# A change to a kernel

A Trainium2 kernel in Tile for eight cores. Each change is traced through the code before it is run; then its result is given, and at the end why.

## The inputs

From the reference program:

~~~python
D_MODEL = 1024
BATCH = 1
SEQ = 512
DEPTH = 1
RET_HEADS = 4
RET_DK = 128
RET_DV = D_MODEL // RET_HEADS
GDN_HEADS = 4
GDN_DK = 128
GDN_DV = D_MODEL // GDN_HEADS
CHUNK = 64
CONV_K = 4
N_GROUPS = 4
EXPERTS_PER_GROUP = 4
TOP_K = 2
D_FF_EXPERT = 512
ROPE_BASE = 10000.0
NORM_EPS = 1e-6
L2_EPS = 1e-6
N_MOD = 6
RET_QK = RET_HEADS * RET_DK
RET_V = RET_HEADS * RET_DV
GDN_QK = GDN_HEADS * GDN_DK
GDN_V = GDN_HEADS * GDN_DV
IN_WIDTHS = (RET_QK, RET_QK, RET_V, RET_V, GDN_QK, GDN_QK, GDN_V, GDN_V, GDN_HEADS, GDN_HEADS, D_MODEL, D_MODEL)
D_IN = sum(IN_WIDTHS)
F32 = jnp.float32
kernel_name = 'hybrid_retention_gdn_hmoe_block'
_drawn_inputs = setup_float32
def setup_float32(seed: int = 0) -> dict:
    key = jax.random.key(0)
    ks = jax.random.split(key, 20)
    L, G, E, F = DEPTH, N_GROUPS, EXPERTS_PER_GROUP, D_FF_EXPERT
    def nrm(k, shape, scale):
        return jax.random.normal(k, shape, F32) * scale
    dt = jnp.exp(jax.random.uniform(ks[8], (L, GDN_HEADS), F32, math.log(1e-3), math.log(1e-1)))
    return {
        'x': nrm(ks[0], (BATCH, SEQ, D_MODEL), 1.0),
        'c': nrm(ks[1], (BATCH, D_MODEL), 1.0),
        'mod_w': nrm(ks[2], (L, D_MODEL, N_MOD * D_MODEL), 0.5 * D_MODEL ** -0.5),
        'mod_b': nrm(ks[3], (L, N_MOD * D_MODEL), 0.02),
        'norm_mix_w': 1.0 + nrm(ks[4], (L, D_MODEL), 0.02),
        'w_in': nrm(ks[5], (L, D_MODEL, D_IN), D_MODEL ** -0.5),
        'gdn_conv_w': nrm(ks[6], (L, CONV_K, 2 * GDN_QK + GDN_V), CONV_K ** -0.5),
        'gdn_a_log': jnp.log(jax.random.uniform(ks[7], (L, GDN_HEADS), F32, 1.0, 16.0)),
        'gdn_dt_bias': dt + jnp.log(-jnp.expm1(-dt)),
        'gdn_norm_w': 1.0 + nrm(ks[9], (L, GDN_DV), 0.02),
        'w_out': nrm(ks[10], (L, D_MODEL, D_MODEL), D_MODEL ** -0.5),
        'norm_ffn_w': 1.0 + nrm(ks[11], (L, D_MODEL), 0.02),
        'w_group': nrm(ks[12], (L, D_MODEL, G), D_MODEL ** -0.5),
        'b_group': nrm(ks[13], (L, G), 0.01),
        'w_router': nrm(ks[14], (L, D_MODEL, G * E), D_MODEL ** -0.5),
        'b_router': nrm(ks[15], (L, G, E), 0.01),
        'w_gate': nrm(ks[16], (L, G, E, D_MODEL, F), D_MODEL ** -0.5),
        'w_up': nrm(ks[17], (L, G, E, D_MODEL, F), D_MODEL ** -0.5),
        'w_down': nrm(ks[18], (L, G, E, F, D_MODEL), F ** -0.5),
        'norm_out_w': 1.0 + nrm(ks[19], (D_MODEL,), 0.02),
    }
def setup_float32(seed=0):
    import zlib
    import numpy as np
    out = dict(_drawn_inputs(seed))
    spreads = {}
    factors = {'mod_b': 2.874,
     'norm_mix_w': 6.74,
     'gdn_norm_w': 8.0,
     'norm_ffn_w': 5.133,
     'b_group': 8.0,
     'b_router': 56.727,
     'norm_out_w': 7.823}
    for name, (base, spread) in spreads.items():
        noise = np.random.default_rng([zlib.crc32(name.encode()), seed]).standard_normal(out[name].shape)
        drawn = base * np.exp(spread * noise) if base else spread * noise
        out[name] = jnp.asarray(drawn.astype(out[name].dtype))
    for name, factor in factors.items():
        out[name] = (out[name] * factor).astype(out[name].dtype)
    return out
def setup_inputs():
    return {k: jnp.asarray(v).astype(jnp.bfloat16) for k, v in setup_float32(0).items()}
~~~

## The kernel

This version passes the check below. Parts that the changes do not touch are left out, as marked.

~~~python
import ml_dtypes
import numpy as np
import concourse.tile as tile
from concourse import mybir, bass
from concourse.kernels.custom_comms.mesh import (
    tile_mesh_allgather_device,
    tile_mesh_alltoall_device,
)
BF = mybir.dt.bfloat16
F32 = mybir.dt.float32
F16 = mybir.dt.float16
AF = mybir.ActivationFunctionType
ALU = mybir.AluOpType
AX = mybir.AxisListType
G8 = [list(range(8))]
T, D, DT = 512, 1024, 8
EPS = 1e-6
RS = 2.0 ** -6
NEG = -1e30
LN10 = float(np.log(1024.0))
OFF = dict(rq=0, rk=512, rv=1024, rg=2048, gq=3072, gk=3584, gv=4096, gz=5120, ga=6144, gb=6148, gta=6152, gtb=7176)
def input_shard_spec():
    c = ("core_a", "core_b", "hbm")
    return {
        "c": (None, c),
        "mod_w": (None, c, None),
        "w_gate": (None, None, None, None, None),
    }
def _tables():
    k = np.arange(128)
    perm = np.zeros((128, 128))
    perm[(k + 64) % 128, k] = 1.0
    i, j = k[None, :], k[:, None]
    bd = ((i // 16) == (j // 16)).astype(np.float64)
    half = 64
    invf = (1.0 / (np.float32(10000.0) ** (np.arange(half, dtype=np.float32) / np.float32(half)))).astype(np.float32)
    ang = (np.arange(T, dtype=np.float32)[:, None] * invf[None, :]).astype(np.float32).astype(np.float64)
    cos = np.tile(np.cos(ang).T, (2, 1))
    sin = np.concatenate([-np.sin(ang).T, np.sin(ang).T], 0)
    x = np.arange(T)[None, :]
    dm = []
    for h in range(4):
# ... lines 43 to 45 left out
    t["f16"] = np.concatenate([np.eye(128), perm, bd, 1.0 - bd, np.tile(1.0 + k[None, :], (128, 1))], 1).astype(np.float16)
# ... lines 47 to 56 left out
def kernel(tc, ins, outs):
    nc = tc.nc
    SP = nc.sync
    tabs = {n: nc.inline_tensor(a, name="tab_" + n) for n, a in _tables().items()}
    cm = tc.tile_pool(name="const", bufs=1)
    cp = cm.__enter__()
    ent = [cm]
    def pool(name, bufs=1, space=None):
        kw = {} if space is None else dict(space=space)
        m = tc.tile_pool(name=name, bufs=bufs, **kw)
        p = m.__enter__()
        ent.append(m)
        return p
    p1m = tc.tile_pool(name="ph1", bufs=1)
    p1 = p1m.__enter__()
    p0m = tc.tile_pool(name="ph0", bufs=1)
# ... lines 73 to 75 left out
    def tl(shape, dt, name):
        return cur[0].tile(shape, dt, name=name)
    PP = pool("psp", 2, bass.MemoryType.PSUM)
    PG = pool("psg", 4, bass.MemoryType.PSUM)
    PS = pool("pss", 2, bass.MemoryType.PSUM)
    def mm(out, lhsT, rhs, start=True, stop=True):
        return nc.tensor.matmul(out, lhsT, rhs, start=start, stop=stop)
    def pp0():
        return PP.tile([128, 512], F32, name="pp")
    def pg0():
        return PG.tile([128, 512], F32, name="pg")
    def psm0():
        return PS.tile([128, 512], F32, name="pss")
    alc = [pp0, pg0, psm0]
    def pp():
        return alc[0]()
    def pg():
        return alc[1]()
    def psm():
        return alc[2]()
    ET = mybir.EngineType
    def warm(n, w=512):
        p = psm()
        for i in range(n):
            mm(p[:, 0:w], wz[:, 0:128], wz[:].unsqueeze(1).to_broadcast([128, w // 128, 128]))
    order = tc.manual_schedule(engines={ET.Activation, ET.SP, ET.PE, ET.DVE})
    order.__enter__()
# ... lines 103 to 105 left out
    xs = p0.tile([128, 4, D], BF, name="xs")
# ... lines 107 to 111 left out
    nc.gpsimd.dma_start(out=c16[:, 0:128], in_=tabs["f16"][:, 0:128])
    id16, perm, bd1, nbd1, iota = (c16[:, q * 128:(q + 1) * 128] for q in range(5))
    mw = p1.tile([128, 6144], BF, name="mw")
    SP.dma_start(out=mw[:, 0:2048], in_=ins["mod_w"][0, :, 0:2048])
# ... lines 116 to 128 left out
    W = {}
    def wload(n, perv):
        t = pw_[0].tile([128, DT, 128], BF, name="w_" + n)
        off = (pid * 128 + OFF[n]) if perv else (hid * 128 + OFF[n])
        SP.dma_start(out=t[:], in_=ins["w_in"][0, :, bass.ds(SP.snap(off), 128)].rearrange("(a p) c -> p a c", p=128))
        W[n] = t
    wload("gk", False)
    wab = tl([128, DT, 8], BF, "wab")
    SP.dma_start(out=wab[:], in_=ins["w_in"][0, :, 6144:6152].rearrange("(a p) c -> p a c", p=128))
    dtb = tl([128, 8], BF, "dtb")
    nc.gpsimd.memset(dtb[:], 0.0)
    nc.gpsimd.dma_start(out=dtb[:, 0:4], in_=ins["gdn_dt_bias"][0:1, :].to_broadcast([128, 4]))
    alg = tl([128, 4], BF, "alg")
    nc.gpsimd.dma_start(out=alg[:], in_=ins["gdn_a_log"][0:1, :].to_broadcast([128, 4]))
    ohh = tl([128, 4], F32, "ohh")
    SP.dma_start(out=ohh[:], in_=tabs["oh"][bass.ds(hid, 1), :].to_broadcast([128, 4]))
    cw = ins["gdn_conv_w"]
    crow = tl([12, 128], BF, "crow")
    for i, off in ((0, hid * 128), (1, hid * 128 + 512), (2, pid * 128 + 1024)):
        SP.dma_start(out=crow[4 * i:4 * i + 4, :], in_=cw[0, :, bass.ds(SP.snap(off), 128)])
    wload("gq", False)
    wload("gv", True)
    c32 = tl([128, 384], F32, "c32")
    SP.dma_start(out=c32[:], in_=tabs["f32"][:, :])
    id32, triu, pairm = (c32[:, q * 128:(q + 1) * 128] for q in range(3))
    wload("gz", True)
    wload("gtb", True)
    epst = tl([128, 1], F32, "epst")
    nc.vector.memset(epst[:], EPS)
# ... lines 158 to 164 left out
    e0 = tl([128, 1], F32, "e0")
    nc.vector.tensor_scalar(e0[:], ccol[:], -80.0, None, op0=ALU.max)
    nc.scalar.activation(e0[:], e0[:], AF.Exp, scale=-1.0)
    nc.vector.tensor_scalar(e0[:], e0[:], 1.0, None, op0=ALU.add)
    nc.vector.reciprocal(e0[:], e0[:])
    sc = tl([128, 1], F16, "sc")
    nc.vector.tensor_mul(sc[:], e0[:], ccol[:])
    def modsend(lo, n, nm):
        pm = psm()
        for q in range(n):
            mm(pm[:, q:q + 1], mw[:, (lo + q) * 128:(lo + q + 1) * 128], sc[:])
        part = cp.tile([128, n], F32, name="mp" + nm)
        nc.scalar.activation(part[:], pm[:, 0:n], AF.Copy)
        allp = cp.tile([128, 8, n], F32, name="ma" + nm)
        tile_mesh_allgather_device(tc, allp[:], part[:], "R p f -> S p R f", replica_groups=G8)
        return allp
    def modrecv(allp, lo, n, nm):
        m = cp.tile([128, n], F32, name="mod" + nm)
        nc.vector.tensor_reduce(out=m[:], in_=allp[:].rearrange("p r f -> p f r"), axis=AX.X, op=ALU.add)
        nc.vector.tensor_add(m[:], m[:], vcol[:, lo:lo + n])
        return m
    cur[0] = p1
    ss = tl([128, 4], F32, "ss")
    sqj = p0.tile([128, D], BF, name="sqj")
    sqk = p0.tile([128, D], BF, name="sqk")
    xh = p0.tile([128, 4, D], F16, name="xh")
    rstd = tl([128, 4], F32, "rstd")
    ssx = tl([128, 2], F32, "ssx")
    def ssq3():
        nc.scalar.activation(sqj[:, 0:512], xs[:, 3, 0:512], AF.Square, accum_out=ssx[:, 0:1])
        nc.vector.scalar_tensor_tensor(sqk[:, 0:512], xs[:, 3, 512:1024], 1.0, xs[:, 3, 512:1024], op0=ALU.mult, op1=ALU.mult, accum_out=ssx[:, 1:2])
        nc.vector.tensor_add(ss[:, 3:4], ssx[:, 0:1], ssx[:, 1:2])
    def ssq(i):
        if i % 2 == 0:
            nc.scalar.activation(sqj[:], xs[:, i, :], AF.Square, accum_out=ss[:, i:i + 1])
        else:
            nc.vector.scalar_tensor_tensor(sqk[:], xs[:, i, :], 1.0, xs[:, i, :], op0=ALU.mult, op1=ALU.mult, accum_out=ss[:, i:i + 1])
    def xnorm(i):
        nc.scalar.activation(rstd[:, i:i + 2], ss[:, i:i + 2], AF.Ln, scale=1.0 / D, bias=epst[:])
        nc.scalar.activation(rstd[:, i:i + 2], rstd[:, i:i + 2], AF.Exp, scale=-0.5)
        for u in (i, i + 1):
            nc.vector.tensor_scalar(xh[:, u, :], xs[:, u, :], rstd[:, u:u + 1], None, op0=ALU.mult)
    warm(10)
    ssq(0)
    mra = modsend(0, 16, "a")
# ... lines 210 to 212 left out
    ssq3()
    warm(18)
    nc.scalar.activation(rstd[:, 2:4], ss[:, 2:4], AF.Ln, scale=1.0 / D, bias=epst[:])
    nc.scalar.activation(rstd[:, 2:4], rstd[:, 2:4], AF.Exp, scale=-0.5)
    m1 = cp.tile([128, 16], F32, name="moda")
    nc.vector.tensor_reduce(out=m1[:], in_=mra[:].rearrange("p r f -> p f r"), axis=AX.X, op=ALU.add)
    for u in (2, 3):
        nc.vector.tensor_scalar(xh[:, u, :], xs[:, u, :], rstd[:, u:u + 1], None, op0=ALU.mult)
    pv = psm()
    pvb = pv[:].bitcast(BF)
    nc.tensor.transpose(pvb[:, 0:73], vrow[0:73, :], idbf[0:73, 0:73])
    vcol = cp.tile([128, 73], F32, name="vcol")
    nc.scalar.activation(vcol[:], pvb[:, 0:73], AF.Copy)
    gnw = vcol[:, 72:73]
    vNO = cp.tile([128, 4, 64, 2], BF, name="vNO")
    nc.gpsimd.tensor_copy(vNO[:], vcol[:, 64:72].rearrange("p (h q) -> p q h", q=4).unsqueeze(2).to_broadcast([128, 4, 64, 2]))
    nc.vector.tensor_add(m1[:], m1[:], vcol[:, 0:16])
    amod = tl([128, 8], F32, "amod")
    nc.vector.scalar_tensor_tensor(amod[:], m1[:, 8:16], 1.0, vcol[:, 48:56], op0=ALU.add, op1=ALU.mult)
    xmT = tl([128, DT, T], F16, "xmT")
    for d2 in range(4):
        px = pg()
# ... lines 235 to 238 left out
        for q in range(2):
            d = 2 * d2 + q
            if d % 2 == 0 or d == 7:
                nc.vector.tensor_scalar(xmT[:, d, :], pxv[:, q * 512:(q + 1) * 512], amod[:, d:d + 1], m1[:, d:d + 1], op0=ALU.mult, op1=ALU.add)
            else:
                nc.scalar.activation(xmT[:, d, :], pxv[:, q * 512:(q + 1) * 512], AF.Identity, scale=amod[:, d:d + 1], bias=m1[:, d:d + 1])
    p0m.__exit__(None, None, None)
    p3m = tc.tile_pool(name="ph3", bufs=1)
    pw_[0] = p3m.__enter__()
    cur[0] = cp
    wload("rk", False)
    wload("rq", False)
    rope = cp.tile([128, 2, 512], F16, name="rope")
    SP.dma_start(out=rope[:], in_=tabs["rope"][:, :].rearrange("p (a t) -> p a t", a=2))
    cos, sin = rope[:, 0, :], rope[:, 1, :]
    wload("rg", True)
    wload("gta", True)
    wload("rv", True)
    dmh = tl([128, T], F16, "dmh")
    SP.dma_start(out=dmh[:], in_=tabs["dm"][bass.ds(SP.snap(hid * 128), 128), :])
# ... lines 259 to 261 left out
    SP.dma_start(out=xo[:], in_=ins["x"][0, bass.ds(SP.snap(pid * 64), 64), :])
    wo = tl([128, DT, D], BF, "wo")
    for q in range(4):
        SP.dma_start(out=wo[:, 2 * q:2 * q + 2, :], in_=ins["w_out"][0, q * 256:(q + 1) * 256, :].rearrange("(a p) c -> p a c", p=128))
    wrb = tl([128, DT, 20], BF, "wrb")
    SP.dma_start(out=wrb[:, :, 0:4], in_=ins["w_group"][0].rearrange("(a p) c -> p a c", p=128))
    SP.dma_start(out=wrb[:, :, 4:20], in_=ins["w_router"][0].rearrange("(a p) c -> p a c", p=128))
    brb = tl([64, 20], BF, "brb")
    SP.dma_start(out=brb[:, 0:4], in_=ins["b_group"][0:1, :].to_broadcast([64, 4]))
    SP.dma_start(out=brb[:, 4:20], in_=ins["b_router"][0].rearrange("g e -> (g e)").unsqueeze(0).to_broadcast([64, 16]))
    wg, wu, wd = [], [], []
    for e in range(2):
        ge, ee = SP.snap(hid), SP.snap(jid * 2 + e)
        for lst, nm in ((wg, "w_gate"), (wu, "w_up")):
            t = tl([128, DT, 512], BF, f"{nm}{e}")
            for q in range(4):
                SP.dma_start(out=t[:, 2 * q:2 * q + 2, :], in_=ins[nm][0, bass.ds(ge, 1), bass.ds(ee, 1), q * 256:(q + 1) * 256, :].rearrange("g e (a p) f -> p (g e a) f", p=128))
# ... lines 279 to 286 left out
    def mkdiag(a):
        for i in range(4):
            nc.vector.tensor_scalar(diag[:, a, i, :], id16[:], ccv[:, a * 4 + i:a * 4 + i + 1], None, op0=ALU.mult)
    def projh(n, p, hf):
        for k in range(4 * hf, 4 * hf + 4):
            mm(p[:], W[n][:, k, :], xmT[:, k, :], start=(k == 0), stop=(k == DT - 1))
    def projT(n):
        p = pp()
        projh(n, p, 0)
        projh(n, p, 1)
        return p
# ... lines 298 to 302 left out
    def conv(a, n):
        cpz = pp()
        for i in range(4):
            mm(cpz[:], diag[:, a, i, :], raws[n][:, 1 + i:1 + i + T], start=(i == 0), stop=(i == 3))
        return cpz
# ... lines 308 to 311 left out
    for n in range(4):
        for k in range(DT):
            mm(pab[:, n * 8:(n + 1) * 8], xmT[:, k, n * 128:(n + 1) * 128], wab[:, k, :], start=(k == 0), stop=(k == DT - 1))
    xab = tl([128, 4, 8], F32, "xab")
    nc.vector.tensor_tensor(xab[:], pab[:, 0:32].rearrange("p (n e) -> p n e", e=8), dtb[:].unsqueeze(1).to_broadcast([128, 4, 8]), op=ALU.add)
    nc.vector.tensor_tensor(xab[:], xab[:], sg8[:].unsqueeze(1).to_broadcast([128, 4, 8]), op=ALU.mult)
    xabs = tl([128, 4, 8], F32, "xabs")
    nc.vector.scalar_tensor_tensor(xabs[:], xab[:], -1.0, xab[:], op0=ALU.mult, op1=ALU.max)
# ... lines 320 to 326 left out
    nc.vector.tensor_mul(ea[:], ea[:], ohh[:])
    nc.vector.tensor_scalar(ea[:], ea[:], -1.0, None, op0=ALU.mult)
    nohh = tl([128, 4], F32, "nohh")
    nc.vector.tensor_scalar(nohh[:], ohh[:], -1.0, None, op0=ALU.mult)
    sp = tl([128, 4, 8], F32, "sp")
    spa = tl([128, 4, 8], F32, "spa")
    ld = tl([128, 4], F32, "ld")
    lb = tl([128, 4], F32, "lb")
    nc.vector.scalar_tensor_tensor(sp[:], xab[:], 0.0, lnl[:], op0=ALU.max, op1=ALU.add)
    nc.vector.tensor_tensor(spa[:, :, 0:4], sp[:, :, 0:4], ea[:].unsqueeze(1).to_broadcast([128, 4, 4]), op=ALU.mult)
    nc.vector.tensor_reduce(out=ld[:], in_=spa[:, :, 0:4], axis=AX.X, op=ALU.add)
    nc.vector.tensor_tensor(spa[:, :, 4:8], sp[:, :, 4:8], nohh[:].unsqueeze(1).to_broadcast([128, 4, 4]), op=ALU.mult)
    nc.vector.tensor_reduce(out=lb[:], in_=spa[:, :, 4:8], axis=AX.X, op=ALU.add)
    nc.vector.tensor_copy(raws["gq"][:, 4:], p[:])
    pgc = psm()
# ... lines 342 to 351 left out
    cK = tl([128, 4], F32, "cK")
    nc.vector.tensor_scalar(cK[:], g[:, 0:4], -1.0, None, op0=ALU.mult)
    nc.vector.tensor_sub(cols[:, 1, :], g[:, 4:8], g[:, 0:4])
    nc.vector.tensor_copy(cols[:, 2, :], lb[:])
# ... lines 356 to 367 left out
    for n in range(4):
        s = slice(n * 128, (n + 1) * 128)
        mm(pRA[:, s], cols[:, 0, n:n + 1].to_broadcast([128, 128]), id32[:], True, False)
        mm(pRA[:, s], idbf[:], mst[:], False, True)
    pqs = pg()
    mm(pqs[:], onesb[:], qsq[:])
# ... lines 374 to 388 left out
    U = tl([128, T], F16, "U")
# ... lines 390 to 394 left out
    for n in range(4):
        s = slice(n * 128, (n + 1) * 128)
        mm(pRQ2[:, s], g[:, n:n + 1].to_broadcast([128, 128]), id32[:], True, False)
        mm(pRQ2[:, s], idbf[:], mca[:], False, True)
    pt = pg()
    ptv = pt[:].bitcast(F16)
# ... lines 401 to 403 left out
    r4 = lambda t: t.rearrange("p (n t) -> p n t", n=4)
    b4 = lambda t: t.unsqueeze(1).to_broadcast([128, 4, 128])
    Ub = tl([128, T], F16, "Ub")
    nc.vector.tensor_tensor(r4(Ub[:]), r4(U[:]), b4(bd1), op=ALU.mult)
# ... lines 408 to 416 left out
    def bc4(col):
        return col.unsqueeze(2).to_broadcast([128, 4, 128])
    id4 = b4(id16)
    def prod(l, r):
        p = pg()
        for n in range(4):
            s = slice(n * 128, (n + 1) * 128)
            mm(p[:, s], l[:, s], r[:, s])
        return p
    def ev(p, name, eng):
        t = tl([128, T], F16, name)
        if eng == "a":
            nc.scalar.activation(t[:], p[:], AF.Copy)
        else:
            nc.vector.tensor_copy(t[:], p[:])
        return t
    def evadd(p, o, name):
        t = tl([128, T], F16, name)
        nc.vector.tensor_tensor(t[:], p[:], o[:], op=ALU.add)
        return t
    IU = tl([128, T], F16, "IU")
    nc.gpsimd.tensor_tensor(r4(IU[:]), r4(Ub[:]), id4, op=ALU.add)
    eI = tl([128, 4, 128], F16, "eI")
    nc.gpsimd.tensor_tensor(eI[:], id4, bc4(ecol[:, 3, :]), op=ALU.mult)
    ro = {}
    fs = {}
    def f_rope(n, hf):
        if hf == 0:
            fs[n] = pp()
        projh(n, fs[n], hf)
        if hf == 1:
            r = tl([128, T], F16, "rr")
            nc.scalar.activation(r[:], fs[n][:], AF.Copy, scale=1.0 if n == "rk" else 128.0 ** -0.5 * RS)
            fs[n + "r"] = r
    def f_rope2(n):
        r = fs[n + "r"]
        p2 = pp()
        mm(p2[:], perm[:], r[:])
        t1 = tl([128, T], F16, "t1")
        nc.vector.tensor_mul(t1[:], r[:], cos[:])
        t2 = tl([128, T], F16, "t2")
        nc.vector.tensor_tensor(t2[:], p2[:], sin[:], op=ALU.mult)
        o = tl([128, T], F16, "ro" + n)
        nc.vector.tensor_add(o[:], t1[:], t2[:])
        ro[n] = o
    rv = tl([128, 4, 128], F16, "rv")
    def f_rv(hf):
        if hf == 0:
            fs["rv"] = pp()
        pv2 = fs["rv"]
        for i in (2 * hf, 2 * hf + 1):
            for k in range(DT):
                mm(pv2[:, i * 128:(i + 1) * 128], xmT[:, k, i * 128:(i + 1) * 128], W["rv"][:, k, :], start=(k == 0), stop=(k == DT - 1))
        if hf == 1:
            nc.scalar.activation(rv[:], pv2[:].rearrange("p (n t) -> p n t", n=4), AF.Copy)
    sd = []
    def f_score(J):
        w = T - 128 * J
        ps = pp()
        mm(ps[:, 0:w], ro["rk"][:, J * 128:(J + 1) * 128], ro["rq"][:, J * 128:])
        t = tl([128, w], F16, f"sd{J}")
        nc.vector.tensor_tensor(t[:], ps[:, 0:w], dmh[:, 0:w], op=ALU.mult)
        sd.append(t)
    def f_por():
        por = psm()
        for J in range(4):
            mm(por[:, J * 128:], rv[:, J, :], sd[J][:], start=(J == 0), stop=(J == 3))
        fs["por"] = por
    def f_gate(n, nm, hf):
# ... lines 486 to 488 left out
        if hf == 1:
# ... lines 490 to 493 left out
            else:
                nc.scalar.activation(z[:], fs[n][:], AF.Tanh, scale=0.5)
                gg = tl([128, T], F16, "gg" + nm)
                nc.vector.scalar_tensor_tensor(gg[:], z[:], 1.0, fs["z" + nm][:], op0=ALU.add, op1=ALU.mult)
                fs["gg" + nm] = gg
    pays, recs = {}, {}
    def stats(p, nm):
        pay = tl([128, 8, 96], F32, "pay" + nm)
        pays[nm] = pay
        sq = ksq if nm == "B" else qsq
        nc.scalar.activation(sq[:], p[:], AF.Square)
        pq = pg()
        mm(pq[:], onesb[:], sq[:])
        return pq
    def stats2(pq, nm):
        nc.scalar.activation(pays[nm][:, :, 32:96], pq[:].rearrange("p (s t) -> p s t", s=8), AF.Copy)
    def send(p, gg, scal, nm):
        nc.vector.scalar_tensor_tensor(pays[nm][:].bitcast(F16)[:, :, 0:64], p[:].rearrange("p (s t) -> p s t", s=8), scal, gg[:].rearrange("p (s t) -> p s t", s=8), op0=ALU.mult, op1=ALU.mult)
        rec = cp.tile([128, 8, 96], F32, name="rec" + nm)
        tile_mesh_alltoall_device(tc, rec[:], pays[nm][:], replica_groups=G8)
        return rec
    def f_set6():
        nc.scalar.preload_act_table_set("natural_log_exp_and_others")
    def f_mod():
        fs["mrb"] = modsend(16, 32, "b")
# ... lines 519 to 529 left out
    def fill(n=1):
        for _ in range(n):
            if fills:
                fills.pop(0)()
# ... lines 534 to 536 left out
    for n in range(4):
        mm(pRQ[:, n * 128:(n + 1) * 128], g[:, n:n + 1].to_broadcast([128, 128]), id32[:])
    eq = tl([128, T], F16, "eq")
    nc.scalar.activation(eq[:], pRQ[:], AF.Exp)
# ... lines 541 to 563 left out
    XDT = evadd(prod(V8, P2T), P2T, "XDT")
# ... lines 565 to 570 left out
    YT = ev(prod(Wf, XDT), "YT", "v")
    Y = ev(pY, "Y", "a")
    nc.vector.tensor_tensor(kv[:, :, 0:128], ktm, bc4(ecol[:, 0, :]), op=ALU.mult)
    IYT = tl([128, T], F16, "IYT")
    nc.gpsimd.tensor_tensor(r4(IYT[:]), r4(YT[:]), id4, op=ALU.add)
    fill()
    pY2 = prod(YT, Y)
# ... lines 578 to 585 left out
    Z = tl([128, 4, 256], F16, "Z")
# ... lines 587 to 592 left out
    QT = evadd(prod(Y4, Q1T), Q1T, "QT")
    fill()
    WU = tl([128, 4, 256], F16, "WU")
# ... lines 596 to 611 left out
    S = tl([128, 4, 128], F16, "S")
# ... lines 613 to 618 left out
    MT = tl([128, 4, 128], F16, "MT")
    nc.vector.scalar_tensor_tensor(MT[:, 1:3, :], pM[:, 128:384].rearrange("p (n t) -> p n t", n=2), -1.0, eI[:, 1:3, :], op0=ALU.mult, op1=ALU.add)
    qg = tl([128, T], F16, "qg")
    nc.vector.tensor_mul(qg[:], qh[:], eq[:])
# ... lines 623 to 628 left out
    for n in (2, 3):
        pS = pg()
        mm(pS[:, 0:128], kg[:, n - 1, :], WU[:, n - 1, 128:256], True, False)
        mm(pS[:, 0:128], MT[:, n - 1, :], S[:, n - 1, :], False, True)
        nc.vector.tensor_copy(S[:, n, :], pS[:, 0:128])
        if n == 2:
# ... lines 635 to 638 left out
    for n in (1, 2, 3):
        s = slice(n * 128, (n + 1) * 128)
        mm(pvn[:, s], QT[:, s], Z[:, n, 128:256], True, False)
        mm(pvn[:, s], wTn[:, s], S[:, n, :], False, True)
    nc.vector.tensor_copy(vn[:, 1:4, :], pvn[:, 128:512].rearrange("p (n t) -> p n t", n=3))
    fill()
    po = pg()
    for n in range(4):
        s = slice(n * 128, (n + 1) * 128)
        v = WU[:, 0, 128:256] if n == 0 else vn[:, n, :]
        if n > 0:
            mm(po[:, s], S[:, n, :], qg[:, s], True, False)
        mm(po[:, s], v, qk[:, s], n == 0, True)
    def rfac1(rec, nm):
        sv = rec[:, :, 32:96].rearrange("p (h j) t -> p h j t", j=2)
        r = cp.tile([128, 4, 64], F32, name="rf" + nm)
        nc.vector.tensor_tensor(r[:], sv[:, :, 0, :], sv[:, :, 1, :], op=ALU.add)
        return r
    rhs_ = {}
    def rfac2(r, eps, sc2, nm):
        epr = cp.tile([128, 1], F32, name="epr" + nm)
        nc.gpsimd.memset(epr[:], 256.0 * eps * sc2)
        nc.scalar.activation(r[:], r[:], AF.Ln, scale=sc2, bias=epr[:])
        rh = cp.tile([128, 4, 64], F16, name="rh" + nm)
        nc.scalar.activation(rh[:], r[:], AF.Exp, scale=-0.5)
        rhs_[nm] = rh
    def rfac3(rec, nm):
        m = cp.tile([128, 8, 64], F16, name="mf" + nm)
        nc.vector.tensor_tensor(m[:].rearrange("p (h j) t -> p h j t", j=2), rec[:].bitcast(F16)[:, :, 0:64].rearrange("p (h j) t -> p h j t", j=2), rhs_[nm][:].unsqueeze(2).to_broadcast([128, 4, 2, 64]), op=ALU.mult)
        return m
    nwh = tl([128, 1], F32, "nwh")
    nc.vector.tensor_scalar(nwh[:], gnw[:], 8.0, None, op0=ALU.mult)
    pqB = stats(po, "B")
    fill()
    stats2(pqB, "B")
    recB = send(po, fs["ggB"], nwh[:], "B")
    while len(fills) > 3:
        fill()
    f_set6()
    fill()
    rB = rfac1(recB, "B")
    rfac2(rB, EPS * 128.0, 1.0, "B")
    fill()
    mB = rfac3(recB, "B")
    fill()
    pqA = stats(fs["por"], "A")
    stats2(pqA, "A")
    recA = send(fs["por"], fs["ggA"], 8.0 / 512, "A")
    cur[0] = cp
    u01 = tl([128, 128], BF, "u01")
    nc.vector.tensor_scalar(u01[:], mst, 0.0, None, op0=ALU.is_ge)
    pxo = psm()
    pxob = pxo[:].bitcast(BF)
    for d in range(DT):
        nc.tensor.transpose(pxob[:, d * 64:(d + 1) * 64], xo[:, d * 128:(d + 1) * 128], idbf[0:64, 0:64])
    xoT = tl([128, 8, 64], BF, "xoT")
    nc.vector.tensor_copy(xoT[:], pxob[:, 0:512].rearrange("p (d t) -> p d t", d=8))
    wr = tl([128, DT, 20], F32, "wr")
    nc.vector.tensor_copy(wr[:], wrb[:])
    m2 = modrecv(fs["mrb"], 16, 32, "b")
    af = tl([128, 8], F32, "af")
    nc.vector.scalar_tensor_tensor(af[:], m2[:, 16:24], 1.0, vcol[:, 56:64], op0=ALU.add, op1=ALU.mult)
    waf = tl([128, DT, 20], F32, "waf")
    nc.vector.tensor_tensor(waf[:], wr[:], af[:].unsqueeze(2).to_broadcast([128, 8, 20]), op=ALU.mult)
    gfh = tl([128, 8], F16, "gfh")
    nc.vector.tensor_copy(gfh[:], m2[:, 24:32])
    phh = [pp(), pp()]
    for d in range(DT):
        for r in range(8):
            mm(phh[d // 4][:, (d % 4) * 64:(d % 4 + 1) * 64], wo[:, r, d * 128:(d + 1) * 128], mB[:, r, :], start=(d % 4 == 0 and r == 0), stop=False)
    rA = rfac1(recA, "A")
    rfac2(rA, EPS * RS * RS, 2.0 ** -18, "A")
    pbr = psm()
    for d in range(DT):
        mm(pbr[0:64, 0:20], m2[:, 8 + d:9 + d].to_broadcast([128, 64]), wr[:, d, :], start=(d == 0), stop=(d == DT - 1))
    pgf = []
    for q in range(2):
        p = pg()
        pgf.append(p)
        for d in range(4):
            mm(p[:, d * 128:(d + 1) * 128], gfh[:, 4 * q + d:4 * q + d + 1].to_broadcast([128, 128]), id16)
    pNO = pg()
    for q in range(4):
        mm(pNO[:, q * 128:(q + 1) * 128], vNO[:, q, :, :].rearrange("p t h -> p (t h)"), idbf)
    mA = rfac3(recA, "A")
    GFr = tl([128, D], F16, "GFr")
    NO = tl([128, 512], F32, "NO")
    for q in range(2):
        nc.scalar.activation(GFr[:, q * 512:(q + 1) * 512], pgf[q][:], AF.Copy)
    nc.scalar.activation(NO[:], pNO[:], AF.Copy)
    brs = tl([64, 20], F32, "brs")
    nc.vector.tensor_tensor(brs[:], pbr[0:64, 0:20], brb[:], op=ALU.add)
    p3m.__exit__(None, None, None)
    p1m.__exit__(None, None, None)
    p2m = tc.tile_pool(name="ph2", bufs=1)
    cur[0] = p2m.__enter__()
    ent.append(p2m)
    for e in range(2):
        ge, ee = SP.snap(hid), SP.snap(jid * 2 + e)
        t = tl([128, 4, D], BF, f"wd{e}")
        for q in range(2):
            SP.dma_start(out=t[:, 2 * q:2 * q + 2, :], in_=ins["w_down"][0, bass.ds(ge, 1), bass.ds(ee, 1), q * 256:(q + 1) * 256, :].rearrange("g e (a p) f -> p (g e a) f", p=128))
        wd.append(t)
    hT = cp.tile([128, 8, 64], F32, name="hT")
    hsq = tl([128, 8, 64], BF, "hsq")
    phs = psm()
    pl = pg()
    for q in range(2):
        for d in range(4 * q, 4 * q + 4):
            for r in range(8):
                mm(phh[q][:, (d % 4) * 64:(d % 4 + 1) * 64], wo[:, r, d * 128:(d + 1) * 128], mA[:, r, :], start=False, stop=(d % 4 == 3 and r == 7))
        for d in range(4 * q, 4 * q + 4):
            nc.vector.scalar_tensor_tensor(hT[:, d, :], phh[q][:, (d % 4) * 64:(d % 4 + 1) * 64], m2[:, d:d + 1], xoT[:, d, :], op0=ALU.mult, op1=ALU.add)
            if d % 2 == 1:
                nc.scalar.activation(hsq[:, d - 1:d + 1, :], hT[:, d - 1:d + 1, :], AF.Square)
    for d in range(DT):
        mm(phs[:, 0:64], onesb[:], hsq[:, d, :], start=(d == 0), stop=(d == DT - 1))
    for d in range(DT):
        mm(pl[0:64, 0:20], hT[:, d, :], waf[:, d, :], start=(d == 0), stop=(d == DT - 1))
    psc = psm()
    for d in range(DT):
        mm(psc[0:64, 0:1], hsq[:, d, :], onesb[:, 0:1], start=(d == 0), stop=(d == DT - 1))
    hr = tl([128, 64], F32, "hr")
    hrh = tl([128, 64], F16, "hrh")
    nc.scalar.activation(hr[:], phs[:, 0:64], AF.Ln, scale=1.0 / D, bias=epst[:])
    nc.scalar.activation(hrh[:], hr[:], AF.Exp, scale=-0.5)
    hc = tl([64, 1], F32, "hc")
    nc.scalar.activation(hc[:], psc[0:64, 0:1], AF.Ln, scale=1.0 / D, bias=epst[0:64, :])
    nc.scalar.activation(hc[:], hc[:], AF.Exp, scale=-0.5)
    hA = tl([128, 8, 64], F16, "hA")
    nc.vector.tensor_tensor(hA[:], hT[:], af[:].unsqueeze(2).to_broadcast([128, 8, 64]), op=ALU.mult)
    hv = tl([128, 4, 64, 2], F16, "hv")
    for h in range(2):
        nc.gpsimd.tensor_copy(hv[:, :, :, h], hT[:, 4 * h:4 * h + 4, :])
    xfb = [tl([128, 4, 64], BF, f"xfb{q}") for q in range(2)]
    xfa = [tl([128, 4, 8, 64], BF, f"xfa{q}") for q in range(2)]
    def xhalf(q):
        sl = slice(4 * q, 4 * q + 4)
        nc.vector.tensor_tensor(hA[:, sl, :], hA[:, sl, :], hrh[:].unsqueeze(1).to_broadcast([128, 4, 64]), op=ALU.mult)
        sf = m2[:, 8 + 4 * q:12 + 4 * q]
        nc.vector.tensor_tensor(xfb[q][:].rearrange("p d (b a) -> p d a b", b=4), hA[:, sl, :].rearrange("p d (a b) -> p d a b", b=4), sf.unsqueeze(2).unsqueeze(3).to_broadcast([128, 4, 16, 4]), op=ALU.add)
        tile_mesh_allgather_device(tc, xfa[q][:], xfb[q][:], "R p d t -> S p d R t", replica_groups=G8)
    xhalf(0)
    lg = tl([64, 20], F32, "lg")
    nc.vector.scalar_tensor_tensor(lg[:], pl[0:64, 0:20], hc[:], brs[:], op0=ALU.mult, op1=ALU.add)
    gm = tl([64, 1], F32, "gm")
    nc.vector.tensor_reduce(out=gm[:], in_=lg[:, 0:4], axis=AX.X, op=ALU.max)
    og = tl([64, 4], F32, "og")
    nc.vector.tensor_scalar(og[:], lg[:, 0:4], gm[:], 1e30, op0=ALU.is_lt, op1=ALU.mult)
    ml = tl([64, 4, 4], F32, "ml")
    nc.vector.tensor_tensor(ml[:], lg[:, 4:20].rearrange("p (g e) -> p g e", g=4), og[:].unsqueeze(2).to_broadcast([64, 4, 4]), op=ALU.subtract)
    mlf = ml[:].rearrange("p g e -> p (g e)")
    m8 = tl([64, 8], F32, "m8")
    nc.vector.max(m8[:], mlf)
    nm1 = tl([64, 1], F32, "nm1")
    nc.vector.tensor_scalar(nm1[:], m8[:, 0:1], -1.0, None, op0=ALU.mult)
    ngm = tl([64, 1], F32, "ngm")
    nc.vector.tensor_scalar(ngm[:], gm[:], -1.0, None, op0=ALU.mult)
    ex = tl([64, 16], F32, "ex")
    nc.scalar.activation(ex[:], mlf, AF.Exp, bias=nm1[:])
    eg = tl([64, 4], F32, "eg")
    gs = tl([64, 1], F32, "gs")
    nc.scalar.activation(eg[:], lg[:, 0:4], AF.Exp, bias=ngm[:], accum_out=gs[:])
    nc.scalar.preload_act_table_set("silu_and_others")
    xhalf(1)
    den = tl([64, 1], F32, "den")
    cmb = tl([64, 16], F32, "cmb")
    nc.vector.scalar_tensor_tensor(cmb[:], mlf, m8[:, 1:2], ex[:], op0=ALU.is_ge, op1=ALU.mult, accum_out=den[:])
    nc.vector.tensor_mul(den[:], den[:], gs[:])
    nc.vector.reciprocal(den[:], den[:])
    cmbb = tl([64, 16], BF, "cmbb")
    nc.vector.tensor_scalar(cmbb[:], cmb[:], den[:], None, op0=ALU.mult)
    py = pg()
    for q in range(4):
        mm(py[:, q * 128:(q + 1) * 128], hv[:, q, :, :].rearrange("p t h -> p (t h)"), id16, start=(q == 0), stop=False)
    warm(5)
    xtok = tl([128, 4, D], BF, "xtok")
    def xtrans(q, h):
        p = pg() if h else pp()
        pb = p[:].bitcast(BF)
        for u in range(2):
            n = 2 * h + u
            for d in range(4):
                nc.tensor.transpose(pb[:, (4 * u + d) * 128:(4 * u + d + 1) * 128], xfa[q][:, d, 2 * n:2 * n + 2, :].rearrange("p r t -> p (r t)"), idbf)
        o, i = xtok[:, 2 * h:2 * h + 2, q * 512:(q + 1) * 512], pb[:, 0:1024].rearrange("p (u c) -> p u c", u=2)
        if h:
            nc.vector.tensor_copy(o, i)
        else:
            nc.scalar.activation(o, i, AF.Copy)
    pct = psm()
    mm(pct[0:16, 0:64], cmbb[:], cbf[0:64, 384:448])
    cpay = tl([16, 64], BF, "cpay")
    nc.vector.tensor_copy(cpay[:], pct[0:16, 0:64])
    crec = tl([2, 8, 64], BF, "crec")
    tile_mesh_alltoall_device(tc, crec[:], cpay[:], "R (S e) t -> S e R t", replica_groups=G8)
    xtrans(0, 0)
    xtrans(0, 1)
    warm(4)
    xtrans(1, 0)
    pcc = psm()
    pccb = pcc[:].bitcast(BF)
    for n in range(4):
        nc.tensor.transpose(pccb[:, 2 * n:2 * n + 2], crec[:, 2 * n:2 * n + 2, :].rearrange("e r t -> e (r t)"), idbf[0:2, 0:2])
    Mk = tl([128, 8], BF, "Mk")
    nc.vector.tensor_scalar(Mk[:], pccb[:, 0:8], 0.0, None, op0=ALU.is_gt)
    xtrans(1, 1)
    ppos = psm()
    mm(ppos[:, 0:8], u01[:], Mk[:], True, False)
    for n in range(3):
        mm(ppos[:, 2 * n + 2:8], onesb[:], Mk[:, 2 * n:2 * n + 2].unsqueeze(1).to_broadcast([128, 3 - n, 2]), False, n == 2)
    for n in range(4):
        mm(ppos[:, 8:10], onesb[:], Mk[:, 2 * n:2 * n + 2], n == 0, n == 3)
    posm = tl([128, 8], F32, "posm")
    nc.vector.scalar_tensor_tensor(posm[:], ppos[:, 0:8], 1.0, Mk[:], op0=ALU.add, op1=ALU.mult)
    posk = tl([128, 8], F32, "posk")
    ccol2 = tl([128, 8], F32, "ccol2")
    cmx = tl([1, 1], F32, "cmx")
    cnt = tl([1, 1], mybir.dt.int32, "cnt")
    Sel = tl([128, 4, 256], BF, "Sel")
    SelW = tl([128, 4, 256], BF, "SelW")
    SelWT = tl([128, 3, 4, 8, 16], BF, "SelWT")
    xg = tl([128, DT, 256], BF, "xg")
    sgt = tl([128, 2, 512], BF, "sgt")
    actt = tl([128, 2, 512], BF, "actt")
    yy = tl([128, 3, D], BF, "yy")
    yb = tl([128, 8, 512], BF, "yb")
    def sel(out, pos, C, w):
        for n in range(4):
            for e in range(2):
                j = 2 * n + e
                o, i, sc1 = out[:, n, e * C:(e + 1) * C], iota[:, 0:C], pos[:, j:j + 1]
                if w:
                    nc.vector.tensor_scalar(o, i, sc1, ccol2[:, j:j + 1], op0=ALU.is_equal, op1=ALU.mult)
                else:
                    nc.vector.tensor_scalar(o, i, sc1, None, op0=ALU.is_equal)
    def gather(C, Sel):
        nk = 512 // (2 * C)
        for k2 in range(DT // nk):
            p = pg() if k2 % 2 else pp()
            for q in range(nk):
                k = nk * k2 + q
                for n in range(4):
                    mm(p[:, q * 2 * C:(q + 1) * 2 * C], xtok[:, n, k * 128:(k + 1) * 128], Sel[:, n, 0:2 * C], start=(n == 0), stop=(n == 3))
            v = p[:].rearrange("p (q c) -> p q c", q=nk)
            h = nk // 2
            k = nk * k2
            nc.scalar.activation(xg[:, k:k + h, 0:2 * C], v[:, 0:h, :], AF.Copy)
            nc.vector.tensor_copy(xg[:, k + h:k + nk, 0:2 * C], v[:, h:nk, :])
    def gateup(p, w, e, C, o):
        for f in range(4):
            for k in range(DT):
                mm(p[:, o + f * C:o + (f + 1) * C], w[e][:, k, f * 128:(f + 1) * 128], xg[:, k, e * C:(e + 1) * C], start=(k == 0), stop=(k == DT - 1))
    def selT(s3, src):
        p = psm()
        pb = p[:].bitcast(BF)
        for n in range(4):
            nc.tensor.transpose(pb[:, n * 128:(n + 1) * 128], src[:, n, :], idbf)
        nc.scalar.activation(SelWT[:, s3].rearrange("c v r a -> c r v a"), pb[:, 0:512].rearrange("c (r v a) -> c r v a", r=8, v=4), AF.Copy)
    def act_(j, pgt, put, n=512):
        nc.scalar.activation(sgt[:, j, 0:n], pgt[:, 0:n], AF.Silu)
        nc.vector.tensor_tensor(actt[:, j, 0:n], put[:, 0:n], sgt[:, j, 0:n], op=ALU.mult)
    def scats(terms, first):
        for b in range(4):
            for hf in range(2):
                p = pp() if hf else pg()
                for i, e in enumerate(terms):
                    mm(p[:], SelWT[:, e, b].rearrange("c r a -> c (r a)"), yy[:, e, hf * 512:(hf + 1) * 512], start=(i == 0), stop=(i == len(terms) - 1))
                o = yb[:, b * 2 + hf, :]
                if not first:
                    nc.vector.tensor_tensor(o, p[:], o, op=ALU.add)
                elif hf:
                    nc.scalar.activation(o, p[:], AF.Copy)
                else:
                    nc.vector.tensor_copy(o, p[:])
    SelR = tl([128, 4, 128], BF, "SelR")
    SelWR = tl([128, 4, 128], BF, "SelWR")
    def rsel(c0):
        nc.vector.tensor_scalar(posk[:], posm[:], -float(c0), None, op0=ALU.add)
        sel(SelR, posk, 64, False)
        sel(SelWR, posk, 64, True)
    def rest():
        gather(64, SelR)
        for e in range(2):
            pgt, put = pp(), pg()
            gateup(pgt, wg, e, 64, 0)
            gateup(put, wu, e, 64, 0)
            act_(e, pgt, put, 256)
        selT(2, SelWR[:])
        for hf in range(2):
            p = pp() if hf else pg()
            for e in range(2):
                for f in range(4):
                    mm(p[e * 64:(e + 1) * 64, :], actt[:, e, f * 64:(f + 1) * 64], wd[e][:, f, hf * 512:(hf + 1) * 512], start=(f == 0), stop=(f == 3))
            nc.vector.tensor_tensor(yy[:, 2, hf * 512:(hf + 1) * 512], p[:], GFr[:, hf * 512:(hf + 1) * 512], op=ALU.mult)
    sel(Sel, posm, 128, False)
    gather(128, Sel)
    nc.vector.tensor_reduce(out=cmx[:], in_=ppos[0:1, 8:10], axis=AX.X, op=ALU.max)
    nc.vector.tensor_copy(cnt[:], cmx[:])
    nc.vector.tensor_copy(ccol2[:], pccb[:, 0:8])
    sel(SelW, posm, 128, True)
    for e in range(2):
        pgt, put = pp(), pg()
        gateup(pgt, wg, e, 128, 0)
        gateup(put, wu, e, 128, 0)
        act_(e, pgt, put)
        if e == 0:
            rsel(128)
            nmax = nc.values_load(cnt[0:1, 0:1], min_val=0, max_val=512)
            tc.mark_branch_hint_location("ovf", hint="LikelyTaken")
    for e in range(2):
        selT(e, SelW[:, :, e * 128:(e + 1) * 128])
    for e in range(2):
        for hf in range(2):
            p = pp() if hf else pg()
            for f in range(4):
                mm(p[:], actt[:, e, f * 128:(f + 1) * 128], wd[e][:, f, hf * 512:(hf + 1) * 512], start=(f == 0), stop=(f == 3))
            nc.vector.tensor_tensor(yy[:, e, hf * 512:(hf + 1) * 512], p[:], GFr[:, hf * 512:(hf + 1) * 512], op=ALU.mult)
    ct = [0, 0, 0]
    def rot(i):
        ct[i] += 1
        return bk[i][ct[i] % 2]
    bk = [[pp0(), pp0()], [pg0(), pg0()], [psm0(), psm0()]]
    alc[:] = [lambda: rot(0), lambda: rot(1), lambda: rot(2)]
    with tc.If(nmax > 128, label="ovf", preferred_fallthrough_block=False) as cmp:
        rest()
        scats((0, 1, 2), True)
        with tc.If(nmax > 192):
            for c0 in (192, 256, 320, 384, 448):
                rsel(c0)
                rest()
                scats((2,), False)
    with cmp.Else():
        scats((0, 1), True)
    alc[:] = [pp0, pg0, psm0]
    nc.scalar.preload_act_table_set("natural_log_exp_and_others")
    ov = outs[0][0].rearrange("s d -> (s d)").rearrange("(r p f) -> p r f", r=8, f=512)
    yr = [tl([128, 8, 256], BF, f"yr{q}") for q in range(2)]
    for q in range(2):
        tile_mesh_alltoall_device(tc, yr[q][:], yb[:, :, q * 256:(q + 1) * 256], "R (S a) u c -> S (a u) R c", replica_groups=G8)
    ys = tl([128, 4, 512], BF, "ys")
    for q in range(2):
        sl = slice(q * 256, (q + 1) * 256)
        nc.vector.tensor_tensor(ys[:, :, sl], yr[q][:, 0:4, :], yr[q][:, 4:8, :], op=ALU.add)
        for r in range(4):
            mm(py[:, sl], idbf, ys[:, r, sl], start=False, stop=(q == 1 and r == 3))
    fsq = tl([128, 512], BF, "fsq")
    fs_ = tl([128, 1], F32, "fs")
    nc.scalar.activation(fsq[:], py[:], AF.Square, accum_out=fs_[:])
    pf = psm()
    mm(pf[:, 0:1], pairm[:], fs_[:])
    fr = tl([128, 1], F32, "fr")
    nc.scalar.activation(fr[:], pf[:, 0:1], AF.Ln, scale=1.0 / D, bias=epst[:])
    nc.scalar.activation(fr[:], fr[:], AF.Exp, scale=-0.5)
    oas = []
    for q in range(2):
        sl = slice(q * 256, (q + 1) * 256)
        fo = tl([128, 256], BF, f"fo{q}")
        nc.vector.scalar_tensor_tensor(fo[:], py[:, sl], fr[:], NO[:, sl], op0=ALU.mult, op1=ALU.mult)
        oa = tl([128, 8, 256], BF, f"oa{q}")
        tile_mesh_allgather_device(tc, oa[:], fo[:], "R p f -> S p R f", replica_groups=G8)
        oas.append(oa)
    for q in range(2):
        sl = slice(q * 256, (q + 1) * 256)
        SP.dma_start(out=ov[0:64, :, sl], in_=oas[q][0:64, :, :])
        nc.scalar.dma_start(out=ov[64:128, :, sl], in_=oas[q][64:128, :, :])
    order.__exit__(None, None, None)
    for m in reversed(ent):
        m.__exit__(None, None, None)
~~~

## The check

Each version is built for the chip and then run in the instruction-level simulator with its race detector on. The run must end, and the outputs must be finite and agree with the reference within bounds. A version can fail by a data race, a semaphore race, a deadlock, NaN or inf, wrong values, a read of memory that it has not written, or a refusal by the build. The simulator fills memory that was never written with NaN and refuses most reads of bytes that still belong to an earlier tile. Tile gives a tile its slot at its first write; tiles of one tag take their slots in the order in which the code first writes them, while other ready work may be reordered; a deadlock over slots is found when the kernel is built. The race detector takes semaphore waits and drains, with what follows from them, as order. Queue order serves between TensorE's matmuls and transposes, except in the row-tile case below; on another engine it does not order a compute instruction's write after an earlier compute instruction's read, whatever the distance. It also counts as data races, when nothing orders them, two engines on one PSUM bank and 32-partition quadrant, reads included; two matmuls from different row tiles of one tiling mode into one bank and quadrant; and two Pool instructions in which different Q7 cores both read or both write the same 16 partitions, the cores being counted from each operand's start partition. A wait on an engine's compute instruction covers its earlier compute instructions. Most reads of SBUF or PSUM bytes last written under another tensor's name are refused, padding included.

## Change 1, to the kernel above

~~~diff
--- before.py
+++ after.py
@@ -753,11 +753,11 @@
                 nc.scalar.activation(hsq[:, d - 1:d + 1, :], hT[:, d - 1:d + 1, :], AF.Square)
     for d in range(DT):
         mm(phs[:, 0:64], onesb[:], hsq[:, d, :], start=(d == 0), stop=(d == DT - 1))
-    for d in range(DT):
-        mm(pl[0:64, 0:20], hT[:, d, :], waf[:, d, :], start=(d == 0), stop=(d == DT - 1))
     psc = psm()
     for d in range(DT):
         mm(psc[0:64, 0:1], hsq[:, d, :], onesb[:, 0:1], start=(d == 0), stop=(d == DT - 1))
+    for d in range(DT):
+        mm(pl[0:64, 0:20], hT[:, d, :], waf[:, d, :], start=(d == 0), stop=(d == DT - 1))
     hr = tl([128, 64], F32, "hr")
     hrh = tl([128, 64], F16, "hrh")
     nc.scalar.activation(hr[:], phs[:, 0:64], AF.Ln, scale=1.0 / D, bias=epst[:])
@@ -804,16 +804,14 @@
     den = tl([64, 1], F32, "den")
     cmb = tl([64, 16], F32, "cmb")
     nc.vector.scalar_tensor_tensor(cmb[:], mlf, m8[:, 1:2], ex[:], op0=ALU.is_ge, op1=ALU.mult, accum_out=den[:])
-    nc.vector.tensor_mul(den[:], den[:], gs[:])
-    nc.vector.reciprocal(den[:], den[:])
     cmbb = tl([64, 16], BF, "cmbb")
-    nc.vector.tensor_scalar(cmbb[:], cmb[:], den[:], None, op0=ALU.mult)
+    nc.vector.tensor_scalar(cmbb[:], cmb[:], den[:], gs[:], op0=ALU.divide, op1=ALU.divide)
     py = pg()
     for q in range(4):
         mm(py[:, q * 128:(q + 1) * 128], hv[:, q, :, :].rearrange("p t h -> p (t h)"), id16, start=(q == 0), stop=False)
-    warm(5)
+    warm(6)
     xtok = tl([128, 4, D], BF, "xtok")
-    def xtrans(q, h):
+    def xtrans(q, h, act=False):
         p = pg() if h else pp()
         pb = p[:].bitcast(BF)
         for u in range(2):
@@ -821,7 +819,7 @@
             for d in range(4):
                 nc.tensor.transpose(pb[:, (4 * u + d) * 128:(4 * u + d + 1) * 128], xfa[q][:, d, 2 * n:2 * n + 2, :].rearrange("p r t -> p (r t)"), idbf)
         o, i = xtok[:, 2 * h:2 * h + 2, q * 512:(q + 1) * 512], pb[:, 0:1024].rearrange("p (u c) -> p u c", u=2)
-        if h:
+        if h and not act:
             nc.vector.tensor_copy(o, i)
         else:
             nc.scalar.activation(o, i, AF.Copy)
@@ -841,14 +839,17 @@
         nc.tensor.transpose(pccb[:, 2 * n:2 * n + 2], crec[:, 2 * n:2 * n + 2, :].rearrange("e r t -> e (r t)"), idbf[0:2, 0:2])
     Mk = tl([128, 8], BF, "Mk")
     nc.vector.tensor_scalar(Mk[:], pccb[:, 0:8], 0.0, None, op0=ALU.is_gt)
-    xtrans(1, 1)
     ppos = psm()
     mm(ppos[:, 0:8], u01[:], Mk[:], True, False)
     for n in range(3):
         mm(ppos[:, 2 * n + 2:8], onesb[:], Mk[:, 2 * n:2 * n + 2].unsqueeze(1).to_broadcast([128, 3 - n, 2]), False, n == 2)
     for n in range(4):
         mm(ppos[:, 8:10], onesb[:], Mk[:, 2 * n:2 * n + 2], n == 0, n == 3)
+    xtrans(1, 1, True)
+    warm(2)
     posm = tl([128, 8], F32, "posm")
+    posh = tl([128, 8], F16, "posh")
+    nc.vector.scalar_tensor_tensor(posh[:], ppos[:, 0:8], 1.0, Mk[:], op0=ALU.add, op1=ALU.mult)
     nc.vector.scalar_tensor_tensor(posm[:], ppos[:, 0:8], 1.0, Mk[:], op0=ALU.add, op1=ALU.mult)
     posk = tl([128, 8], F32, "posk")
     ccol2 = tl([128, 8], F32, "ccol2")
@@ -930,7 +931,7 @@
                 for f in range(4):
                     mm(p[e * 64:(e + 1) * 64, :], actt[:, e, f * 64:(f + 1) * 64], wd[e][:, f, hf * 512:(hf + 1) * 512], start=(f == 0), stop=(f == 3))
             nc.vector.tensor_tensor(yy[:, 2, hf * 512:(hf + 1) * 512], p[:], GFr[:, hf * 512:(hf + 1) * 512], op=ALU.mult)
-    sel(Sel, posm, 128, False)
+    nc.vector.tensor_tensor(Sel[:].rearrange("p n (e c) -> p (n e) c", e=2), iota.unsqueeze(1).to_broadcast([128, 8, 128]), posh[:].unsqueeze(2).to_broadcast([128, 8, 128]), op=ALU.is_equal)
     gather(128, Sel)
     nc.vector.tensor_reduce(out=cmx[:], in_=ppos[0:1, 8:10], axis=AX.X, op=ALU.max)
     nc.vector.tensor_copy(cnt[:], cmx[:])
@@ -974,7 +975,7 @@
     ov = outs[0][0].rearrange("s d -> (s d)").rearrange("(r p f) -> p r f", r=8, f=512)
     yr = [tl([128, 8, 256], BF, f"yr{q}") for q in range(2)]
     for q in range(2):
-        tile_mesh_alltoall_device(tc, yr[q][:], yb[:, :, q * 256:(q + 1) * 256], "R (S a) u c -> S (a u) R c", replica_groups=G8)
+        tile_mesh_alltoall_device(tc, yr[q][:], yb[:, :, q * 256:(q + 1) * 256], "R (S a) u c -> S (a u) R c", replica_groups=G8, stream=f"s{q}")
     ys = tl([128, 4, 512], BF, "ys")
     for q in range(2):
         sl = slice(q * 256, (q + 1) * 256)
@@ -995,7 +996,7 @@
         fo = tl([128, 256], BF, f"fo{q}")
         nc.vector.scalar_tensor_tensor(fo[:], py[:, sl], fr[:], NO[:, sl], op0=ALU.mult, op1=ALU.mult)
         oa = tl([128, 8, 256], BF, f"oa{q}")
-        tile_mesh_allgather_device(tc, oa[:], fo[:], "R p f -> S p R f", replica_groups=G8)
+        tile_mesh_allgather_device(tc, oa[:], fo[:], "R p f -> S p R f", replica_groups=G8, stream=f"s{q}")
         oas.append(oa)
     for q in range(2):
         sl = slice(q * 256, (q + 1) * 256)
~~~

### Trace

1. The diff, hunk by hunk.
 - The `pl` logits matmuls move behind `psc`'s; tags pg and pss.
 - `den` loses its multiply and reciprocal; `cmbb` becomes a two-scalar divide by `den` and `gs`.
 - `warm(5)` becomes `warm(6)`: one more matmul into a pss tile.
 - `xtrans` gains `act`, which moves the `h` evacuation to ScalarE.
 - `xtrans(1, 1, True)` moves behind the `ppos` matmuls, and `warm(2)` is added after it: one new pss tile.
 - New tile `posh`, F16 [128, 8], written from `ppos`.
 - `sel(Sel, posm, 128, False)`, eight instructions, becomes one `tensor_tensor` with `is_equal`.
 - `stream=f"s{q}"` is given to the two final alltoalls and the two final allgathers.

2. `pl` and `psc`. Does first-write order within a tag change? The pss tag sees `phs`, then `psc`, as before. `pl = pg()` is first written a little later, but no other pg tile is first written between its old and new place. `psc` needs a pss slot: the previous pss tiles are `pxo`, read by the `xoT` copy, and `pbr`, read by `brs`. Both reads precede in the code, and neither depends on `pl`. `lg` reads `pl` later still. This closes.

3. The divide. `den` [64, 1] F32 is the `accum_out` of the `cmb` instruction, and `gs` [64, 1] F32 is the `accum_out` of the ScalarE Exp. Both are written before, and both start at partition 0. Two pointer scalars must share a dtype, as the Trainium skill's VectorE page says; both are F32. The value cmb/den/gs equals cmb·1/(den·gs) up to rounding. `den` includes exp(0)=1 for the top expert, so no zero divisor arises, and `gs` includes exp(0)=1 likewise. Zeros in `cmb` stay zeros, so the later `is_gt 0.0` mask is unchanged. Sound.

4. `posh` and the new `Sel`. Are positions exact in F16? `ppos + 1` is at most 512, and F16 holds integers to 2048. `iota` is the F16 slice `c16[:, 512:640]` with values 1 to 128. Masked-out tokens carry 0 and match nothing. The output view `p n (e c) -> p (n e) c` puts row j = 2n+e at n·256 + e·128, the same bytes as `out[:, n, e*C:(e+1)*C]` with C = 128. j=0 is offset 0, j=3 is 256+128=384, j=7 is 768+128=896. Column j of `posh` matches. `posh` has one PSUM tensor input (`ppos`) and one in SBUF (`Mk`), as `posm` has. Values agree with the old `sel`.

5. `xtrans(1, 1, True)`. The tile comes from pg (four slots) and is evacuated by ScalarE. `xtok[:, 2:4, 512:1024]` is written once, before gather reads it. Its place after `ppos` puts eight transposes on PE behind the `ppos` matmuls, which themselves wait for `Mk` on VectorE. `Mk` needs only `pcc`. Nothing there depends on this transpose.

6. The pss tag around `warm(2)`. `PS = pool("pss", 2, bass.MemoryType.PSUM)`: two slots, and with `PP` 2 and `PG` 4 that fills the eight banks. Until the `alc[:] = [lambda ...]` line much later, `psm()` is `psm0`, so every call is a new tile of tag pss. First writes in code order: `warm(6)`, `pct`, `warm(4)`, `pcc`, `ppos`, `warm(2)`, then `selT(0)`. With two slots, `warm(6)` is slot 0, `pct` slot 1, `warm(4)` slot 0 and `pcc` slot 1 (`pct` was read by `cpay`). `ppos` takes slot 0, since the four matmuls of `warm(4)` have no reader. `warm(2)` is then a sixth tile and needs either `pcc` or `ppos` released.

7. Who still reads these two? For `pcc`: `nc.vector.tensor_scalar(Mk[:], pccb[:, 0:8], ...)` comes before, but `nc.vector.tensor_copy(ccol2[:], pccb[:, 0:8])` stands after `gather(128, Sel)`. For `ppos`: `posh` and `posm`, and after the gather `nc.vector.tensor_reduce(out=cmx[:], in_=ppos[0:1, 8:10], ...)`. So both slots are held past the gather. Neither late reader was moved by the diff.

8. Could the late readers run before the gather? `order = tc.manual_schedule(engines={ET.Activation, ET.SP, ET.PE, ET.DVE})` is open until `order.__exit__` near the end, so PE and VectorE keep the code's order. VectorE's order after `ppos` is: `posh`, `posm`, the new `Sel`, the gather's `nc.vector.tensor_copy(xg[:, k + h:k + nk, 0:2 * C], v[:, h:nk, :])` for each `k2`, then `cmx`, `cnt`, `ccol2`. With C = 128, nk = 512//256 = 2, so `k2` runs 0 to 3: four VectorE copies. The first, at k2=0, copies k=1 from a pp tile and needs that tile's matmuls on PE; the middle one, k2=2, copies k=5; the last, k2=3, copies k=7.

9. PE's order is: `ppos` matmuls, eight transposes, the two `warm(2)` matmuls, then the gather's 4·2·4 = 32 matmuls. So `warm(2)` waits for the release of `pcc` or `ppos`. The earlier of the two releases follows `cmx` on VectorE, and `cmx` stands behind the gather's VectorE copies. Those wait for gather matmuls, which stand behind `warm(2)` on PE. The cycle is closed: `warm(2)` → `cmx`/`ccol2` → gather copy at k2=0 → gather matmul at k2=0 → `warm(2)`. Before the change the next pss tile after `ppos` was `selT(0)`, behind both readers in the code, so no cycle existed.

10. Could a third slot exist, or the warm tile reuse one? `warm` calls `psm()` itself, takes no tile argument, and writes `p[:, 0:512]`, a whole 2 KiB bank. There is no spare bank, and the tag has exactly two slots. The extra matmul in `warm(6)` adds none to the tile count and is harmless.

11. `stream=f"s{q}"`: the helper's body is not printed, so what a stream name does is not decided here. It lies after the cycle in any case.

12. Weighing. The arithmetic edits hold. The added `warm(2)` asks for a third pss tile while `pcc` and `ppos` are both still to be read behind instructions that PE can issue only after it. This is fixed by the manual order on PE and VectorE, so it is met on every schedule, when slots are allotted at build. The forecast is a slot deadlock.

Verdict before the run: it deadlocks (chance of passing: 3 in 100).

### Result

The version deadlocked.

~~~text
concourse.bass_interp.DeadlockException: Deadlock detected!
Tile pss_1388 (needed by I-1389, InstMatmult from kernel.py::82) is waiting for a slot of tag 'pss' (without tag= or offset=, a tile's tag is its name) of pool 'pss' (bufs=2); all of that tag's slots are held by pss_1362, pss_1369.
If the tiles on a line above must be live at the same time, raise bufs= for their tag or give some of them another tag.
Core 0, ins I-1390, InstMatmult from kernel.py::82 deadlocked waiting for instruction I-1389, InstMatmult from kernel.py::82 to start in instruction I-1390
Core 0, ins I-1411, InstMatmult from kernel.py::82 deadlocked waiting for instruction I-1390, InstMatmult from kernel.py::82 to start in instruction I-1411
Core 0, ins I-1417, InstMatmult from kernel.py::82 deadlocked waiting for instruction I-1416, InstMatmult from concourse/kernels/
~~~

## Trying a fix

Step 9 found it. Tile pss_1388 is the tile of `warm(2)`, I-1389 and I-1390 are its two matmuls, and the holders pss_1362 and pss_1369 are `pcc` and `ppos`. The two matmuls can take a bank outside `pss`; `pp` has only short-lived tiles there. The message is cut after I-1416.

~~~diff
--- before.py
+++ after.py
@@ -847,5 +847,7 @@
         mm(ppos[:, 8:10], onesb[:], Mk[:, 2 * n:2 * n + 2], n == 0, n == 3)
     xtrans(1, 1, True)
-    warm(2)
+    pwm = pp()
+    for i in range(2):
+        mm(pwm[:, 0:512], wz[:, 0:128], wz[:].unsqueeze(1).to_broadcast([128, 4, 128]))
     posm = tl([128, 8], F32, "posm")
     posh = tl([128, 8], F16, "posh")
~~~

The new tile follows `xtrans(0, 0)` and `xtrans(1, 0)` in tag `pp`, both emptied by ScalarE copies that wait for nothing behind it. It has no reader, so the gather's `pp` tiles get their slots. The next `pss` tile is again `selT(0)`, behind `cmx` and `ccol2`. Still eight banks. The remaining risk is a hidden second fault: the named streams, whose helper is not printed, or the divide with two pointer scalars. Chance of passing: 80 in 100.

The patched version stopped with an error in the simulator.

~~~text
concourse.bass_interp.WorkerFailure: Worker process crashed during simulation: 1 (exit code 1), 2 (exit code 1), 3 (exit code 1), 4 (exit code 1), 5 (exit code 1), 6 (exit code 1), 7 (exit code 1), 8 (exit code 1)
Worker 1 raised NotImplementedError: DVE TensorScalarPtr wait:S[Activation_88]>=73 out=[dt.bfloat16@cmbb_1301_set:[[16, 64], [1, 16]]] in=[dt.float32@cmb_1299_set:[[16, 64], [1, 16]], dt.float32@den_1298_set:[[1, 64], [1, 1]], dt.float32@gs_1287_set:[[1, 64], [1, 1]]] op0=AluOpType.divide reverse0=False op1=AluOpType.divide reverse1=False apply_transpose=False is_tensor_scalar_addr=False is_scalar_tensor_tensor=False is_tensor_tensor_scan=False negate_second_output=False  update:S[DVE_88]++1 layer=timed_kernel: divide, divide has no VectorE implementation on trn2 (neuron-cc rejects it); use Gp [cut]
(The other workers' errors are in this exception's `raised`, and on stderr.)
~~~

### A second try, on top of the first

The first fault is gone: the slot message no longer appears, and the run now reaches a second fault which the deadlock hid. Worker 1 stops on a VectorE instruction with output `cmbb_1301`, input `cmb_1299` and the pointer scalars `den_1298` and `gs_1287`, with op0 and op1 both divide. Its text says that the pair divide, divide has no VectorE implementation on trn2; it is cut after a hint at another engine. The line is change 1's `nc.vector.tensor_scalar(cmbb[:], cmb[:], den[:], gs[:], op0=ALU.divide, op1=ALU.divide)`. Step 3 checked dtype, zeros and value, but not whether the engine has the operation. The repair must supply 1/(den·gs) by supported operations. The kernel before the change did so with a multiply, `reciprocal` and a multiply. No other printed line uses `ALU.divide`.

~~~diff
--- before.py
+++ after.py
@@ -806,5 +806,7 @@
     nc.vector.scalar_tensor_tensor(cmb[:], mlf, m8[:, 1:2], ex[:], op0=ALU.is_ge, op1=ALU.mult, accum_out=den[:])
     cmbb = tl([64, 16], BF, "cmbb")
-    nc.vector.tensor_scalar(cmbb[:], cmb[:], den[:], gs[:], op0=ALU.divide, op1=ALU.divide)
+    nc.vector.tensor_mul(den[:], den[:], gs[:])
+    nc.vector.reciprocal(den[:], den[:])
+    nc.vector.tensor_scalar(cmbb[:], cmb[:], den[:], None, op0=ALU.mult)
     py = pg()
     for q in range(4):
~~~

The three VectorE instructions are those of the kernel that passed, on the same tiles, so `cmbb` gets its old values and no new tile or slot is needed. The rest of change 1 stays. Still unseen by a run are, among others, the `is_equal` over two broadcast inputs, which is plain, and the two named streams of the final collectives, whose helper is not printed. The streams are the main risk. Chance of passing: 82 in 100.

The patched version passed the check.

The run confirms both patches together in the simulator (the patched version was not run on a chip). The first patch cures the slot cycle: the two fillers stay, in a `pp` tile. They add only slot waits in `pp`, for copies and matmuls that stand earlier in the code. The second gives up the two-scalar divide, taking back that part of the change. No run tested the streams or the new `Sel` alone. Copying `ccol2` before `ppos` would also have freed `pcc` in time.

## Why change 1 failed

The deciding rule: a tile takes its slot at its first write, as the check says, and the slot is freed only after every access to the tile. Before the change the late readers of `pcc` and `ppos` were safe, because no `pss` tile was first written between `ppos` and them.

The second fault has its own rule, given by the simulator's message: VectorE on trn2 has no implementation of divide followed by divide, and the compiler rejects it. The earlier multiply, `reciprocal` and multiply kept clear of it.

On a chip. The build stops while the instructions are being ordered, so no program exists and nothing reaches a chip.

The trace in hindsight. The forecast was right. Steps 6 to 9 decided it.

Step 2 is false in "the previous pss tiles are `pxo`, read by the `xoT` copy, and `pbr`": the two before `psc` are `pbr` and `phs`. `phs` takes the slot of `pxo` and `psc` that of `pbr`, whose read into `brs` comes earlier, so the conclusion stands.

Step 3's "Sound" and step 12's "The arithmetic edits hold" are false. The value, dtype and zero arguments are right, but VectorE cannot execute the divide pair. The deadlock hid this until the first patch removed it.

Step 11 left the `stream` argument undecided because the helper is not printed. The patched version keeps those lines and passes, so under this check the doubt is settled.

To carry over. When a warm-up or other filler takes a new tile from a tag with few slots, list the tiles of that tag that still have readers later in the code, and check whether those readers wait for work queued behind the filler on its own engine. When an instruction gets a new operation, check that its engine implements it, besides checking the value.
